# A change to a kernel

A Trainium2 kernel in Tile. Each change is traced through the code before it is run; then its result is given, and at the end why.

## The inputs

From the reference program:

~~~python
D_MODEL = 1024
BATCH = 1
SEQ = 256
DEPTH = 2
HEAD_DIM = 64
BLOCK = 128
ROPE_THETA = 10000.0
EPS = 1e-6
A_HEADS = 8
IDX_HEADS = 4
IDX_DIM = 64
TOPK_MAX = 256
B_Q_HEADS = 8
B_KV_HEADS = 2
WINDOW = 128
C_HEADS = 8
A_WIDTH = A_HEADS * HEAD_DIM
B_WIDTH = B_Q_HEADS * HEAD_DIM
B_KV_WIDTH = B_KV_HEADS * HEAD_DIM
C_WIDTH = C_HEADS * HEAD_DIM
SPLIT_SIZES = (
    A_WIDTH, A_WIDTH, A_WIDTH, A_WIDTH,
    IDX_HEADS * IDX_DIM, IDX_DIM, IDX_HEADS,
    B_WIDTH, B_KV_WIDTH, B_KV_WIDTH, B_WIDTH,
    C_WIDTH, C_WIDTH, C_WIDTH, C_WIDTH,
    D_MODEL, D_MODEL, D_MODEL,
)
D_IN = int(sum(SPLIT_SIZES))
SPLIT_OFFSETS = [int(o) for o in np.cumsum(SPLIT_SIZES)[:-1]]
CTX_LEN = 256
GRID_W = 64
N_MIXERS = 4
GROUP_W = D_MODEL // N_MIXERS
D_MIX = GROUP_W * N_MIXERS
HG_DK = 64
HG_DV = 64
HG_HEADS = GROUP_W // HG_DV
HG_CHUNK = 64
GA_HEADS = GROUP_W // HEAD_DIM
GA_KV = GA_HEADS // 2
DF_V = 64
DF_QK = DF_V // 2
DF_HEADS = GROUP_W // DF_V
WN_KV = WN_HEADS // 2
def setup_inputs(seed=0):
    out = dict(first_inputs(seed))
    for name, value in second_inputs(seed + 1).items():
        if name != "x":
            out[name + "_2"] = value
    return out
def setup_inputs(seed=0):
    import zlib
    import numpy as np
    out = dict(_drawn_inputs(seed))
    spreads = {}
    factors = {'norm_g': 8.0,
     'b_ada': 7.13,
     'sinks': 8.0,
     'w_br_a': 3.265,
     'w_br_b': 3.764,
     'final_g': 2.832,
     'ctx_2': 4.631,
     'b_ada_2': 8.0,
     'hg_lb_logits_2': 8.0,
     'hg_norm_g_2': 45.002,
     'ga_q_norm_g_2': 8.0,
     'ga_k_norm_g_2': 22.012,
     'df_lambda_2': 8.0,
     'df_subln_g_2': 64.0,
     'wn_sink_2': 64.0}
    for name, (base, spread) in spreads.items():
        noise = np.random.default_rng([zlib.crc32(name.encode()), seed]).standard_normal(out[name].shape)
        drawn = base * np.exp(spread * noise) if base else spread * noise
        out[name] = __import__('jax').numpy.asarray(drawn.astype(out[name].dtype))
    for name, factor in factors.items():
        out[name] = (out[name] * factor).astype(out[name].dtype)
    return out
~~~

## The kernel

This version passes the check below. Parts that the changes do not touch are left out, as marked.

~~~python
import math
from collections import deque
from contextlib import ExitStack
import concourse.bass as bass
import concourse.tile as tile
from concourse import mybir
F32 = mybir.dt.float32
F32R = mybir.dt.float32r
BF = mybir.dt.bfloat16
U8 = mybir.dt.uint8
AF = mybir.ActivationFunctionType
OP = mybir.AluOpType
# ... lines 13 to 20 left out
OFF1 = dict(aq=0, ak=512, av=1024, ag=1536, idx=2048, bq=2372, bkv=2884, bg=3140,
# ... lines 22 to 25 left out
def _flat(t):
    n = len(t.shape)
    ax = "abcd"[:n - 1]
    return t.rearrange("p " + " ".join(ax) + " -> p (" + " ".join(ax) + ")")
_CF = (("cfill", (128,)), ("ctri", (128,)), ("cs64", (2, 2, 64)),
       ("cs32", (2, 2, 32)), ("dmask", (4,)))
# ... lines 32 to 37 stand in the diff
    def __getitem__(self, i):
        _, k = i[:2]
        if isinstance(k, int):
            return self.ts[k // 4][(i[0], k % 4) + tuple(i[2:])]
        h = k.start // 4
        return self.ts[h][(i[0], slice(k.start - 4 * h, k.stop - 4 * h)) + tuple(i[2:])]
    def parts(self):
        return [(t, slice(4 * h, 4 * h + 4)) for h, t in enumerate(self.ts)]
# ... lines 46 to 52 stand in the diff
        pool = lambda name, bufs, **k: ctx.enter_context(tc.tile_pool(name=name, bufs=bufs, **k))
        self.const = pool("const", 1)
        self.keep = pool("keep", 1)
        self.wr = pool("wr", 3)
        self.wh = pool("wh", 4)
        self.wl = pool("wl", 4)
        self.wk = pool("wk", 2)
        self.dram = pool("dram", 1, space=bass.MemoryType.DRAM)
        ps = bass.MemoryType.PSUM
        self.pj = pool("pj", 3, space=ps)
        self.lg = pool("lg", 2, space=ps)
        self.tr = pool("tr", 2, space=ps)
        self.py = pool("py", 1, space=ps)
        self.bg = deque()
        self.due = self.rate = 0.0
        self.spare = None
        self.nspare = 0
    def K(self, name, shape, dt=F32, tag=None):
        return self.keep.tile(shape, dt, name=name, tag=tag or name)
    def W(self, name, shape, dt=F32, tag=None):
        tag = tag or name
# ... lines 74 to 81 stand in the diff
        self.nc.tensor.matmul(o, l, r, start=start, stop=stop, skip_group_check=True)
    def T(self, o, i):
        n = i.shape[0]
        self.nc.tensor.transpose(o, i, self.ident[:n, :n])
    def split(self, h, l, x, eng="s"):
        if eng == "s":
            self.nc.scalar.activation(h, x, AF.Copy)
# ... lines 89 to 91 left out
    def load_consts(self):
        nc, I, C = self.nc, self.I, self.const
        cols = C.tile([128, _COLS], F32, name="cols")
        nc.sync.dma_start(out=cols, in_=I["cols"])
        self.colB, self.colA = cols[:, 24:120], cols[:, 120:188]
        self.sel4 = C.tile([128, 128], F32, name="sel4")
        self.ones = C.tile([128, 128], F32, name="ones")
        self.mhalf = C.tile([128, 8], F32, name="mhalf")
        self.cs = C.tile([128, 8, 32], F32, name="cs")
        nc.vector.memset(self.cs, 0.0)
        th = self.W("cth", [128, 24], tag="af")
        nc.scalar.activation(th, cols[:, :24], AF.Tanh, scale=0.5)
        for j in range(3):
            o = 8 * j
            nc.vector.scalar_tensor_tensor(self.cs[:, :, j], th[:, o:o + 8], 1.0, cols[:, o:o + 8],
# ... lines 107 to 116 left out
    def more_consts(self):
        nc, I, C, V = self.nc, self.I, self.const, self.nc.vector
# ... lines 119 to 124 left out
        for t, o, n in ((rows, 0, 280), (dfl, 280, 256)):
            src = I["rows"][o:o + n]
            nc.sync.dma_start(out=t, in_=bass.AP(tensor=src.tensor, offset=src.offset, ap=[[0, 128], [1, n]]))
        self.sink1, self.sink2, self.gq, self.gk = rows[:, :16], rows[:, 16:24], rows[:, 24:152], rows[:, 152:280]
        o = 0
        for name, shape in _CF:
# ... lines 131 to 137 left out
        for name, shape, dt in _CB:
# ... lines 139 to 149 left out
        self.nsink2 = C.tile([128, 8], F32, name="nsink2")
# ... lines 151 to 155 left out
        V.tensor_reduce(sm, pr, axis=AX.X, op=OP.add)
# ... lines 157 to 180 left out
        V.tensor_tensor(self.fA, self.fB, lbs, op=OP.add)
    def raw(self, ap, k0, c0, n, spare=False):
# ... lines 183 to 190 left out
    def wtile(self, ap, c0, n=256, kt=8, pre=None):
        hs, ls = [], []
        for k in range(0, kt, 4):
            r = pre[k // 4] if pre else self.raw(ap, k, c0, n)
            h = self.wh.tile([128, 4, 256], F32R, name="wh", tag="wh")
            l = self.wl.tile([128, 4, 256], F32R, name="wl", tag="wl")
            self.split(h[:, :, :n], l[:, :, :n], r[:, :, :n])
            hs.append(h)
            ls.append(l)
        return tuple(lambda k, c=slice(0, n), t=t: t[k // 4][:, k % 4, c] for t in (hs, ls))
# ... lines 201 to 205 left out
    def fill(self, n, tags):
        keep, self.spare = self.spare, tags
        for _ in range(min(n, len(self.bg))):
            self.bg.popleft()()
        self.spare = keep
    def proj_tok(self, w, n, u):
        p = self.P(self.pj, [128, 2, 256])
        for t in range(2):
            ts = slice(t * 128, t * 128 + 128)
            for k in range(8):
                for i, (a, b) in enumerate(((0, 0), (1, 0), (0, 1))):
                    self.mm(p[:, t, :n], u[a][:, k, ts], w[b](k), start=k == 0 and i == 0,
                            stop=k == 7 and i == 2)
        return p
    def proj_ch(self, w, u, kt=8):
        p = self.P(self.pj, [128, 2, 256])
        for j in range(2):
            cs = slice(j * 128, j * 128 + 128)
            for k in range(kt):
                for i, (a, b) in enumerate(((0, 0), (1, 0), (0, 1))):
                    self.mm(p[:, j, :], w[b](k, cs), u[a][:, k, :], start=k == 0 and i == 0,
                            stop=k == kt - 1 and i == 2)
        return p
    def ada(self, l, blk):
# ... lines 230 to 233 left out
        mod = self.const.tile([128, 24, nv], F32, name=f"mod{blk}{l}")
        def load(n):
            return [self.raw(wa, k, n * 256, 256, True) for k in (0, 4)]
        def job(n, ws=None):
            ws = ws or load(n)
            bias = self.colB[:, 48 * (blk - 1) + 24 * l:48 * (blk - 1) + 24 * l + 24]
            p = self.P(self.pj, [128, 512])
# ... lines 241 to 247 stand in the diff
                self.T(pc[:, j].rearrange("p g v -> p (g v)"), sb[:, 128 * j:128 * j + 128])
            r = self.W("adar", [128, 2, nv])
            nc.vector.tensor_reduce(r, pc[:, :, :, v0:v0 + nv].rearrange("p j g v -> p j v g"), axis=AX.X, op=OP.add)
            nc.vector.scalar_tensor_tensor(mod[:, 2 * n:2 * n + 2, :], r, 0.5,
                                           bias[:, 2 * n:2 * n + 2][:, :, None].to_broadcast([128, 2, nv]),
                                           op0=OP.mult, op1=OP.add)
        return mod, [lambda ws=None, n=n: job(n, ws) for n in range(12)], load
    def chan_sum(self, x, square=False):
        p = self.P(self.lg, [128, 512])
        for k in range(8):
            if square and k % 2 == 0:
                q = self.W("th", [128, 2, 256])
# ... lines 260 to 262 left out
        sb = self.W("cs", [128, 256])
        self.nc.scalar.activation(sb, p[:, :256], AF.Copy)
        return sb
    def mean_row(self, x):
        sb = self.chan_sum(x)
        p = self.P(self.lg, [128, 512])
        self.mm(p[:, :256], self.sel4, sb)
        return p[:, :256]
    def rstd_row(self, x, eps):
        V = self.nc.vector
        sb = self.chan_sum(x, True)
        p = self.P(self.lg, [128, 512])
        for t in range(2):
            self.mm(p[:, 256 + t:257 + t], sb[:, 128 * t:128 * t + 128], self.sel4[:, 0:1])
        c = self.W("rc", [128, 2])
# ... lines 278 to 293 left out
    def rope(self, dst, src, H, cs, D=64, axial=False, dup=False):
        V = self.nc.vector
        n = H * D
        src = src[:, :, :n]
# ... lines 298 to 322 left out
    def tok_to_ch(self, dst, src, scale=1.0, n=2):
# ... lines 324 to 328 left out
    def probs(self, hs, L, logits, nm, ss, nsink=None):
        nc = self.nc
        nh = len(hs)
        p = self.P(self.lg, [128, nh, L])
# ... lines 333 to 335 left out
        nc.vector.tensor_reduce(nmx, p, axis=AX.X, op=OP.max, negate=True)
        if nsink is not None:
            nc.vector.tensor_tensor(nmx, nmx, nsink[:, sl], op=OP.min)
        e = self.W("pe", [128, nh, L])
        for j, h in enumerate(hs):
            nc.scalar.activation(e[:, j, :], p[:, j, :], AF.Exp, bias=nm[:, h:h + 1], accum_out=ss[:, h:h + 1])
        return e
    def p_times_v(self, e, hs, L, y, v):
        nst = L // 128
        p = self.P(self.tr, [128, 4, 128])
        ef = e.rearrange("p h (s c) -> p (h s) c", c=128)
        nb = ef.shape[1]
        for b in range(nb):
            self.T(p[:, b, :], ef[:, b, :])
        pt = self.W("pt", [128, 4, 128])
        self.nc.scalar.activation(pt[:, :nb], p[:, :nb], AF.Copy)
        for j, h in enumerate(hs):
            for s in range(nst):
                self.mm(y[:, h, :], pt[:, j * nst + s, :], v(h, s), start=s == 0, stop=s == nst - 1)
    def softmax_scale(self, nm, ss, H, sink=None):
        nc = self.nc
        if sink is not None:
            es = self.W("es", [128, 8])[:, :H]
            nc.vector.tensor_tensor(es, nm, sink, op=OP.add)
            nc.scalar.activation(es, es, AF.Exp)
            nc.vector.tensor_tensor(ss, ss, es, op=OP.add)
# ... lines 362 to 371 stand in the diff
        nc = self.nc
        th = self.W("th", [128, 2, 256])
        nc.scalar.activation(th, p, AF.Tanh, scale=0.5)
        nc.vector.scalar_tensor_tensor(dst, th, 1.0, p, op0=OP.add, op1=OP.mult)
    def affine_split(self, h, l, x, scale, bias, r=None):
        V = self.nc.vector
        for k in range(8):
            t = self.W("af", [128, 256])
            if r is None:
# ... lines 381 to 385 left out
    def block1(self, l, xT, mod, pre):
        nc, V, A = self.nc, self.nc.vector, self.nc.scalar
        wi = self.I["w_in"][l]
        r = self.rstd_row(xT, EPS)
        g1 = self.W("g1", [128, 8])
        for n in range(0, 8, 2):
            V.scalar_tensor_tensor(g1[:, n:n + 2], mod[:, 8 + n:10 + n, 0], 1.0,
                                   self.colA[:, 8 + 8 * l + n:10 + 8 * l + n], op0=OP.add, op1=OP.mult)
        u = self.pair("u", ("uh", "ul"))
        self.affine_split(u[0], u[1], xT, g1, mod[:, 0:8, 0], r)
        if l == 1:
            self.fill(4, ["a4", "a5", "a6", "g1", "g2", "g3", "t3a", "t3b"])
        def tiles(nm, n):
            for i in range(n):
                yield i, self.wtile(wi, OFF1[nm] + 256 * i)
                self.after_tile()
        f2 = lambda t: t.rearrange("p t h d -> p t (h d)")
        iqT = self.K("iqT", [128, 3, 256], tag="s3")
        iws = self.K("iws", [128, 2, 4])
        w = self.wtile(wi, OFF1["idx"], pre=pre.get("idx"))
        ro = self.W("ro", [128, 2, 4, 64])
# ... lines 407 to 410 left out
        def qk_a(w, dst, sc):
            ro = self.W("ro", [128, 2, 4, 64])
# ... lines 413 to 418 left out
        ro = self.W("ro", [128, 2, 4, 64])
# ... lines 420 to 424 left out
        for t in range(2):
            L = 128 * (t + 1)
            S = self.W("score", [128, 256])[:, :L]
# ... lines 428 to 457 left out
        def gate(m):
            for i, w in tiles(m + "g", 2):
                self.gate_silu(gT[m][:, 2 * i:2 * i + 2], self.proj_ch(w, u))
# ... lines 461 to 475 left out
        for i, w in tiles("bq", 2):
            ro = self.W("ro", [128, 2, 4, 64])
            self.rope(ro, self.proj_tok(w, 256, u), 4, self.cs1)
            self.tok_to_ch(bqT[:, 2 * i:2 * i + 2], f2(ro), 0.125)
        for i, w in tiles("bkv", 1):
            p = self.proj_tok(w, 256, u)
            A.activation(bv, p[:, :, 128:256], AF.Copy)
            ro = self.W("ro", [128, 2, 4, 64])
            self.rope(ro.rearrange("p t (h a) d -> p t h a d", a=2), p, 2, self.cs1, dup=True)
            self.tok_to_ch(bkT, f2(ro))
        ysB = self.causal_softmax(8, ("n1", "t2"), bqT, lambda h: bkT[64 * (h % 2):64 * (h % 2) + 64, h // 4],
# ... lines 487 to 489 left out
                                  sink=self.sink1[:, 8 * l:8 * l + 8], nsink=self.nsink1[:, 8 * l:8 * l + 8])
# ... lines 491 to 493 left out
        for mi, m in enumerate("acb"):
# ... lines 495 to 499 left out
            for n in range(4):
                cs = slice(2 * n, 2 * n + 2)
# ... lines 502 to 510 left out
        g4 = self.W("g4", [128, 8])
# ... lines 512 to 526 left out
    def weights_t(self, e, hs, L, nm, ss, sink=None):
# ... lines 528 to 543 left out
        pt = self.W("pt", [128, 4, 128])
        nc.scalar.activation(pt[:, :nb], p[:, :nb], AF.Copy)
        return pt
    def causal_softmax(self, H, tags, qT, kT, v, mask, sink=None, nsink=None):
        ys = []
        for t in range(2):
            L = 128 * (t + 1)
            nh, nst = 512 // L, t + 1
            nm, ss = self.stat("nm"), self.stat("ss")
# ... lines 553 to 576 left out
    def stick(self, qT, kT, v, g, Y):
        nc, V, A = self.nc, self.nc.vector, self.nc.scalar
# ... lines 579 to 617 left out
        V = self.nc.vector
# ... lines 619 to 630 left out
    def residual(self, n, r, g, b, name):
        V = self.nc.vector
        if g is not None:
            ag = self.W("mg", [128, 8])
            V.tensor_scalar(ag, g, ALPHA, None, op0=OP.mult)
        if b is not None:
            ab = self.W("mb", [128, 8])
            V.tensor_scalar(ab, b, ALPHA, None, op0=OP.mult)
        for k in range(8):
            if r is None:
# ... lines 641 to 643 left out
            if b is not None:
# ... lines 645 to 649 left out
    def norm_layer(self, x):
        V = self.nc.vector
        s = self.mean_row(x)
        for k in range(0, 8, 2):
            V.scalar_tensor_tensor(x[:, k:k + 2], s[:, None, :].to_broadcast([128, 2, 256]), -1.0 / 1024,
                                   x[:, k:k + 2], op0=OP.mult, op1=OP.add)
        return self.rstd_row(x, LN_EPS)
    def forget(self, l, d, p, FT, KT):
        V = self.nc.vector
        th = self.W("th", [128, 2, 256])
        self.nc.scalar.activation(th, p, AF.Tanh, scale=0.5)
        for c in range(2):
            i = 2 * d + c
# ... lines 663 to 669 stand in the diff
            cmp_ = self.W("gc", [128, 2, 2, 2, 32])
            ks = self.W("kc", [128, 2, 256])
            V.tensor_tensor(ks, KT[:, 0], KT[:, 1], op=OP.add)
        def rhs(h, t0, w, b):
            a = QT[64 * (h % 2):64 * (h % 2) + 64, 0, h // 2, t0:t0 + 1]
            return _ap(QT, a, [[2 * b, w // (2 * b)], [512 + b, 2], [1, b]])
        def small(lhs, rh, first, mask):
            for a in range(2):
# ... lines 678 to 684 left out
                if first:
                    A.activation(cmp_[:, a], p, AF.Copy)
                else:
                    V.copy_predicated(cmp_[:, a].rearrange("p c t n -> p (c t) n"),
                                      mask[:, None, :].to_broadcast([128, 4, 32]),
                                      p.rearrange("p c t n -> p (c t) n"))
        def diag_view(a, base, st):
            return _ap(att, att[:, 0, a, 0, base:base + 1], [[256, 2], [st, 2], [1, 128]])
        if out:
            small(ks, lambda h, t0: QT[64 * (h % 2):64 * (h % 2) + 64, 0, h // 2, t0:t0 + 32], True, None)
            V.tensor_tensor(QT[:, 1], QT[:, 0], FT[:, 1], op=OP.mult)
            V.tensor_tensor(QT[:, 0], QT[:, 0], FT[:, 0], op=OP.mult)
        for lev in range(8):
            b = 1 << lev
            if out and b < 128:
                kc = self.W("kc", [128, 2, 256])
                A.activation(_ap(kc, kc, [[b, 2], [2 * b, 256 // b], [1, b]]),
# ... lines 702 to 730 left out
            if out:
                q = _ap(QT, QT, [[512 + b, 2], [2 * b, nb], [1, b]])
                V.tensor_tensor(q, q, _ap(FT, FT[:, 0, 0, b:b + 1], [[512 - b, 2], [2 * b, nb], [0, b]]), op=OP.mult)
            k = _ap(KT, KT, [[512 + b, 2], [2 * b, nb], [1, b]])
            V.tensor_tensor(k, k, _ap(FT, FT[:, 1, 0, b:b + 1], [[-(512 + b), 2], [2 * b, nb], [0, b]]), op=OP.mult)
            if lev < 7:
                f = _ap(FT, FT, [[2 * b, 2 * nb]])
                V.tensor_tensor(f, f, _ap(FT, FT[:, 0, 0, b:b + 1], [[2 * b, 2 * nb]]), op=OP.mult)
        ns = None
        if state:
            kt = self.K("ktok", [128, 4, 2, 128], tag="a4")
            for c in range(4):
                if c % 2 == 0:
                    p = self.P(self.tr, [128, 2, 2, 128])
                for t in range(2):
                    self.T(p[:, c % 2, t], KT[:, c // 2, c % 2, 128 * t:128 * t + 128])
                if c % 2:
                    A.activation(kt[:, c - 1:c + 1], p, AF.Copy)
            ns = self.K("S0", [128, 4, 128], tag="b2")
            V.memset(ns, 0.0)
            p = self.P(self.tr, [128, 4, 128])
            for c in range(4):
                for t in range(2):
                    self.mm(p[:, c], kt[:, c, t], v(t, c % 2), start=t == 0, stop=t == 1)
            for a in range(2):
# ... lines 756 to 762 stand in the diff
            if S0 is not None:
                for d in range(2):
                    for ct in range(2):
                        self.mm(y[:, t, 2 * ct:2 * ct + 2], QT[:, 1 - d, ct, 128 * t:128 * t + 128],
                                S0[:, 2 * d + ct], start=first, stop=False)
                        first = False
            for h in range(4):
                for s in range(2):
                    self.mm(y[:, t, h], att[:, s, h % 2, h // 2, 128 * t:128 * t + 128],
                            v(s, h // 2)[:, 64 * (h % 2):64 * (h % 2) + 64], start=first, stop=h == 3 and s == 1)
                    first = False
        y = y.rearrange("p t h d -> p (t h) d")
# ... lines 775 to 788 stand in the diff
            nm, ss = self.stat("nm"), self.stat("ss")
            pts = {}
            for hs in ([[0, 2], [1, 3]] if nh == 2 else [[h] for h in range(4)]):
                def logits(p):
                    for j, h in enumerate(hs):
                        b = 64 * (h % 2)
                        self.mm(p[:, j, :], qT[b:b + 64, h // 2, t * 128:t * 128 + 128],
                                kT[b:b + 64, h // 2, k0:k0 + L], start=j == 0, stop=masks is None)
                    if masks is not None:
                        m, st = masks[t]
                        self.mm(p[:, :, 128 * st:128 * st + 128], self.identb, m, start=False, stop=True)
                e = self.probs(hs, L, logits, nm, ss, nsink)
                pt = self.weights_t(e, hs, L, nm, ss, sink)
                for j, h in enumerate(hs):
                    pts[h] = pt[:, j * nst:j * nst + nst]
                if h % 2:
                    for c in range(h // 2 if nh == 1 else 0, h // 2 + 1):
                        for s in range(nst):
# ... lines 807 to 816 stand in the diff
        for t in range(2):
            nm, ss = self.stat("nm"), self.stat("ss")
            for h in range(4):
                qz = self.W("qz", [128, 2, 128])
                ct = h // 2
                mo = 2 * (h % 2)
                V.tensor_tensor(qz, qT[:, ct:ct + 1, t * 128:t * 128 + 128].to_broadcast([128, 2, 128]),
                                self.dmask[:, mo:mo + 2, None].to_broadcast([128, 2, 128]), op=OP.mult)
                es = []
                for ms in ([[0], [1]] if L == 512 else [[0, 1]]):
                    def logits(p):
                        for j, m in enumerate(ms):
                            self.mm(p[:, j, :], qz[:, m], kT[:, ct, k0:k0 + L])
                    e = self.probs([2 * h + m for m in ms], L, logits, nm, ss)
                    es += [e[:, j, :] for j in range(len(ms))]
                c = self.W("dc", [128, 1])
                V.reciprocal(c, ss[:, 2 * h + 1:2 * h + 2])
                V.scalar_tensor_tensor(c, ss[:, 2 * h:2 * h + 1], self.nlam[:, l:l + 1], c, op0=OP.mult, op1=OP.mult)
                V.scalar_tensor_tensor(es[0], es[1], c, es[0], op0=OP.mult, op1=OP.add)
                self.p_times_v(es[0][:, None, :], [0], L, y[:, 4 * t + h:4 * t + h + 1], lambda _, s, h=h: v(h, s))
            V.reciprocal(r[:, 4 * t:4 * t + 4], ss[:, 0:8:2])
        sq = self.sumsq(y)
        V.tensor_tensor(sq, sq, r, op=OP.mult)
# ... lines 840 to 861 stand in the diff
        for g in (self.gq, self.gk):
            t = self.W("csg", [128, 2, 2, 64])
            gl = g[:, 64 * l:64 * l + 64]
            gs = gl.rearrange("p (b a d) -> p b a d", b=2, a=2)[:, :, ::-1, :]
            for tt in range(2):
                V.tensor_tensor(t[:, tt, 0], self.cs64[:, tt, 0], gl, op=OP.mult)
                V.tensor_tensor(t[:, tt, 1].rearrange("p (b a d) -> p b a d", b=2, a=2),
                                self.cs64[:, tt, 1].rearrange("p (b a d) -> p b a d", b=2, a=2), gs, op=OP.mult)
            out.append(t)
        return out
    def block2(self, l, R, H, mod, context_done):
        nc, V, A = self.nc, self.nc.vector, self.nc.scalar
        wi = self.I["w_in_2"][l]
        st = ("c", "x")
        qs = st if l == 0 else ("x",)
        si = {"x": 0, "c": 1}
        key = {s: slice(256 * si[s], 256 * si[s] + 256) for s in st}
        k0L = {"x": (0, 512), "c": (256, 256)}
        f2 = lambda t: t.rearrange("p t h d -> p t (h d)")
# ... lines 881 to 889 stand in the diff
            self.after_tile()
        def gate(m):
            streams(self.wtile(wi, 2816 + 256 * m), qs, lambda s, w: self.gate_silu(
                G[s][:, 2 * m:2 * m + 2], self.proj_ch(w, H[s])))
        def mixer_a(ss):
            for s in ss:
                FT[s], KT[s] = (self.K(n + s, [128, 2, 2, 256], tag=tag[n + s]) for n in ("FT", "KT"))
                ai[s] = self.K("ai" + s, [128, 2, 256], tag=tag["ai" + s])
                QT[s] = self.K("QT" + s, [128, 2, 2, 256], tag=tag["QT" + s]) if s in qs else None
            for d in range(2):
                streams(self.wtile(wi, 512 + 256 * d), ss, lambda s, w: self.forget(
                    l, d, self.proj_ch(w, H[s]), FT[s], KT[s]))
            q = [s for s in ss if s in qs]
            if q:
                streams(self.wtile(wi, 0), q, lambda s, w: self.gate_silu(QT[s][:, 0], self.proj_ch(w, H[s])))
# ... lines 905 to 912 stand in the diff
            A.activation(xn, p[:, :, :n], AF.Copy)
            sq = self.W("th", [128, 2, 256])[:, :, :n]
            A.activation(sq, xn, AF.Square)
            r = self.W("rec", [128, 8])[:, :2 * H_]
            V.tensor_reduce(r, sq.rearrange("p t (h d) -> p t h d", d=64), axis=AX.X, op=OP.add)
            self.rstd_small(r, r)
            V.tensor_tensor(xn.rearrange("p t (h d) -> p t h d", d=64), xn.rearrange("p t (h d) -> p t h d", d=64),
                            r.rearrange("p (t h) -> p t h", t=2)[:, :, :, None].to_broadcast([128, 2, H_, 64]),
                            op=OP.mult)
            return xn
        def q_b(s, w):
            xn = normed(self.proj_tok(w, 256, H[s]), 4)
            ro = self.W("ro", [128, 2, 4, 64])
            if s == "x":
                self.rope(ro, xn, 4, csq, axial=True)
            else:
                V.tensor_tensor(ro, xn.rearrange("p t (h d) -> p t h d", d=64),
                                self.gq[:, None, None, 64 * l:64 * l + 64].to_broadcast([128, 2, 4, 64]), op=OP.mult)
            self.tok_to_ch(qB[:, si[s]], f2(ro), 0.125)
        def kv_b(s, w):
            p = self.proj_tok(w, 256, H[s])
            A.activation(vB[:, 2 * si[s]:2 * si[s] + 2], p[:, :, 128:], AF.Copy)
            xn = normed(p, 2)
            ro = self.W("ro", [128, 2, 4, 64])
            rk = ro.rearrange("p t (k a) d -> p t k a d", a=2)
            if s == "x":
                self.rope(rk, xn, 2, csk, axial=True, dup=True)
            else:
                for t in range(2):
                    V.tensor_tensor(rk[:, t], xn[:, t].rearrange("p (k d) -> p k d", k=2)[:, :, None]
                                    .to_broadcast([128, 2, 2, 64]),
                                    self.gk[:, None, None, 64 * l:64 * l + 64].to_broadcast([128, 2, 2, 64]), op=OP.mult)
            self.tok_to_ch(kB[:, :, key[s]], f2(ro))
# ... lines 946 to 953 stand in the diff
            if s == "x":
                self.rope(f2(ro).rearrange("p t (h d) -> p t h d", d=32), p, 8, self.cs32, D=32, axial=True)
            else:
                A.activation(f2(ro), p, AF.Copy)
            self.tok_to_ch(dst, f2(ro))
# ... lines 959 to 966 stand in the diff
            if s == "x":
                self.rope(ro, p, 4, self.cs64, axial=True)
            else:
                A.activation(f2(ro), p, AF.Copy)
            self.tok_to_ch(qD[:, si[s]], f2(ro), 0.125)
        def kv_d(s, w):
            p = self.proj_tok(w, 256, H[s])
            A.activation(vD[:, 2 * si[s]:2 * si[s] + 2], p[:, :, 128:], AF.Copy)
            ro = self.W("ro", [128, 2, 4, 64])
            rk = ro.rearrange("p t (k a) d -> p t k a d", a=2)
            if s == "x":
                self.rope(rk, p, 2, self.cs64, axial=True, dup=True)
            else:
                for t in range(2):
                    A.activation(rk[:, t], p[:, t, :128].rearrange("p (k d) -> p k d", k=2)[:, :, None]
                                 .to_broadcast([128, 2, 2, 64]), AF.Copy)
            self.tok_to_ch(kD[:, :, key[s]], f2(ro))
# ... lines 984 to 1006 stand in the diff
                w = self.wtile(self.I["w_out_2"][l], 256 * n)
                p = self.proj_ch(w, Y)
                for j in range(2):
                    k = 2 * n + j
                    V.scalar_tensor_tensor(X[:, k], p[:, j], g2[:, k, si[s]:si[s] + 1], X[:, k],
# ... lines 1012 to 1063 stand in the diff
def build(ctx, tc, I, out, dbg=None):
    N = Net(ctx, tc, I, out, dbg)
    nc = N.nc
    def flush(left=0):
        while len(N.bg) > left:
            N.bg.popleft()()
    N.load_consts()
    mod, jobs, load = N.ada(0, 1)
    N.spare = ["t3a", "t3b", "a1", "a2", "a3", "a4", "a5", "a6", "a7", "g1", "g2", "g3", "t1"]
    ws = {0: load(0)}
    N.ident = N.const.tile([128, 128], F32, name="ident")
    nc.sync.dma_start(out=N.ident, in_=I["ident"])
    ws[4] = load(4)
    xT = N.K("xT", [128, 8, 256])
    nc.sync.dma_start(out=xT, in_=I["x"])
# ... lines 1079 to 1081 left out
    pre = {"idx": [N.raw(N.I["w_in"][0], k, OFF1["idx"], 256) for k in (0, 4)]}
    t = N.K("pre", [128, 8, 256], tag="t2")
    for k in (0, 4):
        nc.sync.dma_start(out=t[:, k:k + 4], in_=N.I["w_in"][0][k * 128:k * 128 + 512, :256].rearrange(
            "(k p) n -> p k n", p=128))
    pre["aq"] = [t[:, 0:4], t[:, 4:8]]
    t = N.K("pre", [128, 8, 68], tag="n2")
    nc.sync.dma_start(out=t, in_=N.I["w_in"][0][:, OFF1["idx"] + 256:OFF1["idx"] + 324].rearrange(
        "(k p) n -> p k n", p=128))
    pre["iw"] = [t[:, 0:4], t[:, 4:8]]
    N.load_cs1()
    N.spare = ["t3a", "t3b"]
    N.bg.extend(jobs[8:])
    for l in range(2):
        nmod, jobs, _ = N.ada(1, 1) if l == 0 else N.ada(0, 2)
        N.bg.extend(jobs)
        N.rate = 0.32 if l == 0 else 0.2
        N.due = -2.0 if l == 0 else 0.0
# ... lines 1100 to 1106 stand in the diff
    def stream(l, s, x, r, g, b, mod):
        H[s] = N.pair("h" + s, {"x": ("uh", "ul"), "c": ("t1", "t2")}[s])
        sc, bi = N.mod_cols(g, b, mod, 0 if s == "x" else 1)
        N.affine_split(H[s][0], H[s][1], x, sc, bi, r)
        if s == "x" or l == 0:
            R[s] = N.residual(x, r, g, b, f"res{s}{l}")
    stream(0, "c", X, None, None, None, mod)
    stream(0, "x", xT, N.rstd_row(xT, EPS), N.colA[:, 0:8], None, mod)
    nmod, jobs, _ = N.ada(1, 2)
    N.bg.extend(jobs)
    N.rate = 0.8
    ln = lambda l: (N.colA[:, 24 + 8 * l:32 + 8 * l], N.colA[:, 40 + 8 * l:48 + 8 * l])
# ... lines 1119 to 1125 stand in the diff
    g, b = ln(1)
    for k in range(8):
        nc.vector.scalar_tensor_tensor(xT[:, k], xT[:, k], g[:, k:k + 1], r, op0=OP.mult, op1=OP.mult)
        nc.scalar.activation(xT[:, k], xT[:, k], AF.Identity, bias=b[:, k:k + 1])
        nc.sync.dma_start(out=out[:, k], in_=xT[:, k])
_INS = ["w_ada", "w_in", "w_br_a", "w_br_b", "w_br_c", "w_out", "w_in_2", "w_out_2", "w_ada_2"]
def _arrays(inputs):
# ... lines 1133 to 1135 left out
    col = lambda n: inputs[n].reshape(-1, 128).T
    twice = lambda n: np.concatenate([inputs[n].T, inputs[n].T], 0)
# ... lines 1138 to 1179 left out
def kernel(**inputs):
# ... lines 1181 to 1185 left out
    I = {n: nc.dram_tensor(n, a.shape, mybir.dt.from_np(a.dtype), kind="ExternalInput").ap()
# ... lines 1187 to 1193 left out
~~~

## The check

Each version is built for the chip and then run in the instruction-level simulator with its race detector on. The run must end, and the outputs must be finite and agree with the reference within bounds. A version can fail by a data race, a semaphore race, a deadlock, NaN or inf, wrong values, a read of memory that it has not written, or a refusal by the build. The simulator fills memory that was never written with NaN and refuses most reads of bytes that still belong to an earlier tile. Tile gives a tile its slot at its first write; tiles of one tag take their slots in the order in which the code first writes them, while other ready work may be reordered; a deadlock over slots is found when the kernel is built.

## Change 1, to the kernel above

~~~diff
--- before.py
+++ after.py
@@ -32,6 +32,7 @@
 _COLS = 188
 _CB = (("identb", (128,), BF), ("bandm", (3, 128), BF), ("gmask", (5, 32), U8), ("gmask32", (128,), U8),
        ("gmask64", (128,), U8))
+ORDER = ("aSsqkvBbpCDgFcdO", "eSKfsqkvbpcdg")
 class Halves:
     def __init__(self, ts):
         self.ts = ts
@@ -46,7 +47,7 @@
 def _parts(t):
     return t.parts() if isinstance(t, Halves) else [(t, slice(0, 8))]
 class Net:
-    BUFS = {"th": 3, "pe": 3, "ro": 2, "rt2": 1, "pt": 4, "rstd": 1, "score": 1, "adas": 1, "cs": 1, "rc": 1, "g1": 1, "g2": 1, "g4": 1}
+    BUFS = {"th": 3, "pe": 3, "ro": 2, "rt2": 1, "pt": 3, "kc": 1, "gc": 1, "rstd": 1, "score": 1, "cs": 1, "rc": 1, "g1": 1, "g2": 1, "g4": 1}
     def __init__(self, ctx, tc, I, out, dbg=None):
         self.tc, self.nc, self.I, self.out = tc, tc.nc, I, out
         self.dbg = dbg or (lambda *a: None)
@@ -74,8 +75,8 @@
         return self.wk.tile(shape, dt, name=name, tag=tag, bufs=self.BUFS.get(tag))
     def P(self, pool, shape, dt=F32):
         return pool.tile(shape, dt, name="ps")
-    def halves(self, name):
-        return Halves([self.K(name + t, [128, 4, 256], tag=t) for t in ("t3a", "t3b")])
+    def halves(self, name, tags):
+        return Halves([self.K(name, [128, 4, 256], tag=t) for t in tags])
     def pair(self, name, tags):
         return tuple(self.K(name + s, [128, 8, 256], F32R, tag=t) for s, t in zip("hl", tags))
     def mm(self, o, l, r, start=True, stop=True):
@@ -241,7 +242,7 @@
             for k in range(8):
                 g = 32 * (k % 4)
                 self.mm(p[g:g + 32, :256], self.cs[:, k, :], ws[k // 4][:, k % 4, :], start=k < 4, stop=k >= 4)
-            sb = self.W("adas", [128, 256])
+            sb = self.W("adas", [128, 256], tag="score")
             nc.scalar.activation(sb, p[:, :256], AF.Copy)
             pc = self.P(self.tr, [128, 2, 4, 32])
             for j in range(2):
@@ -362,10 +363,9 @@
         r = self.W("rec", [128, 8])[:, :H]
         nc.vector.reciprocal(r, ss)
         return r
-    def y_scale(self, y, r, H, tag=None):
-        ysb = self.K("ys", [128, H, 64], tag=tag) if tag else self.W("ysb", [128, H, 64])
-        self.nc.vector.tensor_tensor(ysb, y, r[:, :, None].to_broadcast([128, H, 64]), op=OP.mult)
-        return ysb
+    def y_scale(self, y, r, ys):
+        self.nc.vector.tensor_tensor(ys.rearrange("p (h d) -> p h d", d=64), y,
+                                     r[:, :, None].to_broadcast([128, 8, 64]), op=OP.mult)
     def stat(self, name):
         return self.W(name, [128, 8])
     def gate_silu(self, dst, p):
@@ -663,7 +663,7 @@
             V.tensor_scalar(FT[:, 1 - d, c], th[:, c], self.fB[:, l, i:i + 1], self.fA[:, l, i:i + 1],
                             op0=OP.mult, op1=OP.add)
         V.tensor_scalar(KT[:, d], FT[:, 1 - d], -0.5, 0.5, op0=OP.mult, op1=OP.add)
-    def gla(self, FT, KT, QT, out, state, S0, v, atag, ytag):
+    def gla(self, FT, KT, QT, out, state, S0, v, atag, ys):
         nc, V, A = self.nc, self.nc.vector, self.nc.scalar
         if out:
             att = self.K("att", [128, 2, 2, 2, 256], tag=atag)
@@ -756,7 +756,7 @@
                 r = slice(64 * a, 64 * a + 64)
                 A.activation(ns[r, :, r], p[r, :, r], AF.Copy)
         if not out:
-            return None, ns
+            return ns
         y = self.P(self.py, [128, 2, 4, 64])
         for t in range(2):
             first = True
@@ -775,14 +775,15 @@
         ss = self.sumsq(y)
         r = self.W("rec", [128, 8])
         self.rstd_small(r, ss)
-        return self.y_scale(y, r, 8, ytag), ns
+        self.y_scale(y, r, ys())
+        return ns
     def sumsq(self, y):
         sq = self.W("th", [128, 8, 64])
         self.nc.scalar.activation(sq, y, AF.Square)
         ss = self.W("ssq", [128, 8])
         self.nc.vector.tensor_reduce(ss, sq, axis=AX.X, op=OP.add)
         return ss
-    def gqa(self, qT, kT, k0, L, v, ytag, masks=None, sink=None, nsink=None):
+    def gqa(self, qT, kT, k0, L, v, ys, masks=None, sink=None, nsink=None):
         nh, nst = 512 // L, L // 128
         y = self.P(self.py, [128, 2, 256])
         for t in range(2):
@@ -807,10 +808,8 @@
                             for a in range(2):
                                 self.mm(y[64 * a:64 * a + 64, c, 128 * t:128 * t + 128], v(c, s),
                                         pts[2 * c + a][:, s], start=s == 0, stop=s == nst - 1)
-        ys = self.K("ys", [128, 2, 256], tag=ytag)
-        self.nc.scalar.activation(ys, y, AF.Copy)
-        return ys
-    def diff(self, l, qT, kT, k0, L, v, ytag):
+        self.nc.scalar.activation(ys().rearrange("p (c n) -> p c n", c=2), y, AF.Copy)
+    def diff(self, l, qT, kT, k0, L, v, ys):
         V = self.nc.vector
         y = self.P(self.py, [128, 8, 64])
         r = self.W("rec", [128, 8])
@@ -840,22 +839,19 @@
         V.tensor_tensor(sq, sq, r, op=OP.mult)
         self.rstd_small(sq, sq)
         V.tensor_tensor(r, r, sq, op=OP.mult)
-        return self.y_scale(y, r, 8, ytag)
-    def finish2(self, ys, g, gain=None):
+        self.y_scale(y, r, ys())
+    def finish2(self, ys, g, chan, gain):
         V = self.nc.vector
-        if len(ys.shape) == 3 and ys.shape[2] == 256:
-            V.tensor_tensor(g, ys, g, op=OP.mult)
+        if chan:
+            V.tensor_tensor(g, ys.rearrange("p (c n) -> p c n", c=2), g, op=OP.mult)
             return
         p = self.P(self.tr, [128, 2, 2, 128])
-        src = ys.rearrange("p (t h) d -> p t (h d)", t=2)
+        src = ys.rearrange("p (t n) -> p t n", t=2)
         for j in range(2):
             for t in range(2):
                 self.T(p[:, j, t], src[:, t, 128 * j:128 * j + 128])
         p = p.rearrange("p j t n -> p j (t n)")
-        if gain is None:
-            V.tensor_tensor(g, p, g, op=OP.mult)
-        else:
-            V.scalar_tensor_tensor(g, p, gain, g, op0=OP.mult, op1=OP.mult)
+        V.scalar_tensor_tensor(g, p, gain, g, op0=OP.mult, op1=OP.mult)
     def qk_gain(self, l):
         V = self.nc.vector
         out = []
@@ -881,9 +877,17 @@
         csq, csk = self.qk_gain(l)
         G, ys, FT, KT, QT, ai, S0 = {}, {}, {}, {}, {}, {}, {}
         tag = dict(FTc="a4", KTc="a5", QTc="a6", aic="n1", atc="at", FTx="a1", KTx="a2", QTx="a3", aix="b1", atx="xT",
-                   kB="g1", vB="s3", kC="g3", Ax="a1", Bx="a5", Cx="a3", Dx="a2", Ac="a6", Bc="a4", Cc="at", Dc="b1")
+                   kB="g1", vB="s3", kC="g3", qD="t3a", kD="t3b", vD="n1", Ac="a6", Ax="a1", Bc="w1", Bx="w1", Cc="at",
+                   Dc="at", Cx="a3", Dx="a3")
         if l == 1:
-            tag.update(FTc="t3a", KTc="t3b", kB="a6", vB="at", kC="a4")
+            tag.update(FTc="t3a", KTc="t3b", kB="a6", vB="at", kC="a4", qD="g3", vD="w2")
+        pairs = {}
+        def out_tile(m, s):
+            t = tag[m + s]
+            if t not in pairs:
+                pairs[t] = iter(self.K("ys", [128, 2, 512], tag=t)[:, i] for i in range(2))
+            ys[m, s] = next(pairs[t])
+            return ys[m, s]
         def streams(w, ss, act):
             for s in ss:
                 act(s, w)
@@ -905,8 +909,9 @@
             streams(self.wtile(wi, 256), ss, lambda s, w: A.activation(
                 ai[s], self.proj_tok(w, 256, H[s]), AF.Copy))
         def scan(s):
-            ys["A", s], S0[s] = self.gla(FT[s], KT[s], QT[s], s in qs, s == "c", S0["c"] if s == "x" else None,
-                                         lambda tt, c: ai[s][:, tt, 128 * c:128 * c + 128], tag["at" + s], tag["A" + s])
+            S0[s] = self.gla(FT[s], KT[s], QT[s], s in qs, s == "c", S0["c"] if s == "x" else None,
+                             lambda tt, c: ai[s][:, tt, 128 * c:128 * c + 128], tag["at" + s],
+                             lambda: out_tile("A", s))
         def normed(p, H_):
             n = 64 * H_
             xn = self.W("th", [128, 2, 256])[:, :, :n]
@@ -946,8 +951,8 @@
         def mixer_b(s):
             k0, L = k0L[s]
             vo = 2 * si[s]
-            ys["B", s] = self.gqa(qB[:, si[s]], kB, k0, L,
-                                  lambda c, q: vB[:, vo + q, 64 * c:64 * c + 64], tag["B" + s])
+            self.gqa(qB[:, si[s]], kB, k0, L,
+                     lambda c, q: vB[:, vo + q, 64 * c:64 * c + 64], lambda: out_tile("B", s))
         def qk_c(s, w, dst):
             p = self.proj_tok(w, 256, H[s])
             ro = self.W("ro", [128, 2, 4, 64])
@@ -959,8 +964,8 @@
         def mixer_c(s):
             k0, L = k0L[s]
             vo = 2 * si[s]
-            ys["C", s] = self.diff(l, qC[:, si[s]], kC, k0, L, lambda h, q: vC[:, vo + q, 64 * h:64 * h + 64],
-                                   tag["C" + s])
+            self.diff(l, qC[:, si[s]], kC, k0, L, lambda h, q: vC[:, vo + q, 64 * h:64 * h + 64],
+                      lambda: out_tile("C", s))
         def q_d(s, w):
             p = self.proj_tok(w, 256, H[s])
             ro = self.W("ro", [128, 2, 4, 64])
@@ -984,23 +989,23 @@
         def mixer_d(s):
             k0, L = k0L[s]
             vo = 2 * si[s]
-            ys["D", s] = self.gqa(qD[:, si[s]], kD, k0, L,
-                                  lambda c, q: vD[:, vo + q, 64 * c:64 * c + 64], tag["D" + s],
-                                  masks=[(self.bandm[:, 1], 1), (self.bandm[:, 2], 0)] if s == "x" else None,
-                                  sink=self.sink2[:, 4 * l:4 * l + 4], nsink=self.nsink2[:, 4 * l:4 * l + 4])
+            self.gqa(qD[:, si[s]], kD, k0, L,
+                     lambda c, q: vD[:, vo + q, 64 * c:64 * c + 64], lambda: out_tile("D", s),
+                     masks=[(self.bandm[:, 1], 1), (self.bandm[:, 2], 0)] if s == "x" else None,
+                     sink=self.sink2[:, 4 * l:4 * l + 4], nsink=self.nsink2[:, 4 * l:4 * l + 4])
         sub = self.W("sub", [128, 1])
         V.tensor_scalar(sub, self.colA[:, 58 + l:59 + l], 1.0 - self.lam_init[l], None, op0=OP.mult)
         gains = {"A": self.colA[:, 56 + l:57 + l], "B": None, "C": sub, "D": None}
         def finish(s):
             for i, m in enumerate("ABCD"):
-                self.finish2(ys[m, s], G[s][:, 2 * i:2 * i + 2], gains[m])
-        g2 = self.W("g2", [128, 8, 2])
-        V.tensor_scalar(g2, mod[:, 16:24], 0.5, None, op0=OP.mult)
+                self.finish2(ys[m, s], G[s][:, 2 * i:2 * i + 2], m in "BD", gains[m])
         def output(s):
+            g2 = self.W("g2", [128, 8, 2])
+            V.tensor_scalar(g2, mod[:, 16:24], 0.5, None, op0=OP.mult)
             Y = self.pair("y" + s, {"x": ("uh", "ul"), "c": ("t1", "t2")}[s])
             for k in range(0, 8, 2):
                 self.split(Y[0][:, k:k + 2], Y[1][:, k:k + 2], G[s][:, k:k + 2])
-            X = self.K("Xx", [128, 8, 256], tag="xT") if s == "x" else self.halves("X")
+            X = self.K("Xx", [128, 8, 256], tag="xT") if s == "x" else self.halves("X", ("a2", "g1"))
             for t, ks in _parts(X):
                 nc.sync.dma_start(out=t, in_=R[s][:, ks])
             for n in range(4):
@@ -1012,52 +1017,54 @@
                                            op0=OP.mult, op1=OP.add)
                 self.after_tile()
             return X, self.norm_layer(X)
-        first = [("c", "x")] if l == 0 else [("c",), ("x",)]
         qB = self.K("qB", [128, 2, 2, 256], tag="a7")
         kB = self.K("kB", [128, 2, 512], tag=tag["kB"])
         vB = self.K("vB", [128, 4, 128], tag=tag["vB"])
-        for ss in first:
-            mixer_a(ss)
+        T = {}
+        def need(n, shape, t):
+            if n not in T:
+                T[n] = self.K(n, shape, tag=t)
+            return T[n]
+        def proj_b(ss):
             q = [s for s in ss if s in qs]
             if q:
                 streams(self.wtile(wi, 1024), q, q_b)
             streams(self.wtile(wi, 1280), ss, kv_b)
-            for s in ss:
-                scan(s)
-            if ss == ("c",):
-                kC = self.K("kC", [128, 2, 512], tag=tag["kC"])
-                streams(self.wtile(wi, 1792), ss, lambda s, w: qk_c(s, w, kC[:, :, key[s]]))
-        qC = self.K("qC", [128, 2, 2, 256], tag="g2")
-        if l == 0:
-            kC = self.K("kC", [128, 2, 512], tag=tag["kC"])
-        vC = self.K("vC", [128, 4, 256], tag="n2")
-        streams(self.wtile(wi, 1536), qs, lambda s, w: qk_c(s, w, qC[:, si[s]]))
-        streams(self.wtile(wi, 1792), first[-1], lambda s, w: qk_c(s, w, kC[:, :, key[s]]))
-        streams(self.wtile(wi, 2048), st, lambda s, w: A.activation(
-            vC[:, 2 * si[s]:2 * si[s] + 2], self.proj_tok(w, 256, H[s]), AF.Copy))
-        for s in qs:
-            mixer_b(s)
-        qD = self.K("qD", [128, 2, 2, 256], tag="a7")
-        kD = self.K("kD", [128, 2, 512], tag="g1")
-        vD = self.K("vD", [128, 4, 128], tag="s3")
-        streams(self.wtile(wi, 2304), qs, q_d)
-        streams(self.wtile(wi, 2560), st, kv_d)
-        self.spare = None
-        if l == 0:
-            mixer_c("c")
-            mixer_d("c")
-        else:
-            mixer_c("x")
-            mixer_d("x")
-        for s in qs:
-            G[s] = self.K("Gx", [128, 8, 256], tag="xT") if s == "x" else self.halves("G")
-        for m in range(4):
-            gate(m)
-        if l == 0:
-            finish("c")
-            mixer_c("x")
-            mixer_d("x")
-            context_done(*output("c"))
+        def keys_c(ss):
+            nonlocal kC
+            kC = need("kC", [128, 2, 512], tag["kC"])
+            streams(self.wtile(wi, 1792), ss, lambda s, w: qk_c(s, w, kC[:, :, key[s]]))
+        def queries_c():
+            nonlocal qC
+            qC = need("qC", [128, 2, 2, 256], "g2")
+            streams(self.wtile(wi, 1536), qs, lambda s, w: qk_c(s, w, qC[:, si[s]]))
+        def values_c():
+            nonlocal vC
+            vC = need("vC", [128, 4, 256], "n2")
+            streams(self.wtile(wi, 2048), st, lambda s, w: A.activation(
+                vC[:, 2 * si[s]:2 * si[s] + 2], self.proj_tok(w, 256, H[s]), AF.Copy))
+        def proj_d():
+            nonlocal qD, kD, vD
+            qD = self.K("qD", [128, 2, 2, 256], tag=tag["qD"])
+            kD = self.K("kD", [128, 2, 512], tag=tag["kD"])
+            vD = self.K("vD", [128, 4, 128], tag=tag["vD"])
+            streams(self.wtile(wi, 2304), qs, q_d)
+            streams(self.wtile(wi, 2560), st, kv_d)
+        def gates(ms):
+            for s in qs:
+                if s not in G:
+                    G[s] = self.K("Gx", [128, 8, 256], tag="xT") if s == "x" else self.halves("G", ("a4", "a5"))
+            for m in ms:
+                gate("ABCD".index(m))
+        qC = kC = vC = qD = kD = vD = None
+        steps = dict(a=lambda: (mixer_a(("c", "x")), proj_b(("c", "x"))), e=lambda: (mixer_a(("c",)), proj_b(("c",))),
+                     f=lambda: (mixer_a(("x",)), proj_b(("x",))), S=lambda: scan("c"), s=lambda: scan("x"),
+                     q=queries_c, k=lambda: keys_c(qs), K=lambda: keys_c(("c",)), v=values_c, p=proj_d,
+                     B=lambda: mixer_b("c"), b=lambda: mixer_b("x"), C=lambda: mixer_c("c"), c=lambda: mixer_c("x"),
+                     D=lambda: mixer_d("c"), d=lambda: mixer_d("x"), g=lambda: gates("ABCD"), h=lambda: gates("AB"),
+                     i=lambda: gates("CD"), F=lambda: finish("c"), O=lambda: context_done(*output("c")))
+        for step in ORDER[l]:
+            steps[step]()
         finish("x")
         self.dbg(f"Gx{l}", G["x"])
         return output("x")
@@ -1100,7 +1107,7 @@
         N.block1(l, xT, mod, pre if l == 0 else {})
         flush(4)
         mod = nmod
-    X = N.halves("cT")
+    X = N.halves("cT", ("t3a", "t3b"))
     for t, ks in X.parts():
         nc.sync.dma_start(out=t, in_=I["ctx_2"][:, ks])
     H, R = {}, {}
@@ -1119,7 +1126,8 @@
     def context_done(x, r):
         flush()
         stream(1, "c", x, r, *ln(0), nmod)
-    N.fill(4, ["a7", "g1", "g2", "g3"])
+    N.spare = None
+    N.fill(2, ["a7", "g1", "g2", "g3"])
     x, r = N.block2(0, R, H, mod, context_done)
     stream(1, "x", x, r, *ln(0), nmod)
     xT, r = N.block2(1, R, H, nmod, None)
~~~

### Trace

1. The diff, hunk by hunk.
 - `ORDER` is new: layer 0 runs "aSsqkvBbpCDgFcdO", layer 1 "eSKfsqkvbpcdg".
 - `BUFS`: "pt" 4 to 3, "kc" and "gc" set to 1, "adas" removed; the ada tile moves to tag "score".
 - `halves` takes its tags: cT in t3a/t3b, X in a2/g1, G in a4/a5.
 - `y_scale`, `gla`, `gqa` and `diff` write into a view obtained by calling `ys()`.
 - `finish2` takes `chan` and always uses `gain` otherwise.
 - The tag table changes: qD t3a, kD t3b, vD n1, Ac a6, Ax a1, Bc and Bx w1, Cc and Dc at, Cx and Dx a3; layer 1 overrides some.
 - `pairs` and `out_tile` hand out two [128, 512] views per tag.
 - `g2` moves into `output`; the steps become closures; `N.fill(2, ...)` follows `N.spare = None`.

2. "pt" with 3 slots. For L=512, nh is 1: h=0 and h=1 each make a pt, and at odd h both are consumed, so two are held. For L=256, nh is 2, hs are [0,2] and [1,3], again two held. `p_times_v` holds one at a time. Three slots cover this.

3. "kc" with 1 slot: `ks` is read by the first `small`, then each level writes a new `kc`. Is an older one read after a newer one's write? The printed uses are the call `small(ks, ...)` before the loop and one `kc` per level; the level bodies are partly left out. "gc" has one `cmp_` per `gla` call in the printed lines.

4. "adas" in "score": both are [128, 256] fp32, 1024 bytes per partition. In `job`, the tile is written by an activation and read by two transposes at once. The score loop in `block1` is partly left out, so whether a job falls inside it cannot be formed from the printed lines.

5. Operand shapes. `y_scale` views a [128, 512] slice as (8, 64), matching y. `gqa` views it as (2, 256), matching [128, 2, 256]. `finish2` for "BD" multiplies (2, 256) by G's two columns; A and C always have a gain (a colA column, or `sub`), so dropping the `None` branch loses nothing. G is SBUF and p is the only PSUM tensor input there.

6. The allocator of outputs:
 `pairs[t] = iter(self.K("ys", [128, 2, 512], tag=t)[:, i] for i in range(2))`
 `ys[m, s] = next(pairs[t])`
 When does `self.K` run? A generator expression evaluates only its outermost iterable, `range(2)`, at creation. The element expression, which includes the `self.K(...)` call, is evaluated on each `next`. So the first `next` makes a tile and yields `[:, 0]`; the second makes a second tile and yields its `[:, 1]`. The two outputs do not share one tile: they are two tiles of one tag in `self.keep = pool("keep", 1)`, with a single slot.

7. Where are two requests made on one tag? In layer 0: A/c takes a6 once and A/x takes a1 once, so these are harmless. Step "B" takes w1 with i=0. Step "b" takes w1 with i=1, a second tile. "C" and "D" do the same on at, and "c" and "d" on a3.

8. First collision, w1. `mixer_b("c")` ends with `activation(ys()..., y, Copy)`, the first write of tile w1-1. Its reader is `finish("c")` in step "F", through `V.tensor_tensor(g, ys..., g)`. `mixer_b("x")` ends with the first write of w1-2. It needs the slot of w1-1, so it must follow the `finish2` of B/c. That read comes later in the code, but different engines and reordering are possible. Can the read run first?

9. What `finish2` of B/c needs: G["c"][:, 2:4], produced by `gate(1)` through `gate_silu`. That writes `th = self.W("th", [128, 2, 256])` before its product. Tag "th" has 3 slots, and its tiles are first written in code order. Between "b" and "g" in the order stand "C" and "D". Step "C" calls `diff`, whose `sumsq(y)` allocates `sq` with tag "th" and writes it from y. So the gate's th may not be first written until the th of `diff("c")` is.

10. What `diff("c")` needs: `y = self.P(self.py, [128, 8, 64])`, and `self.py = pool("py", 1, space=ps)` has one bank's slot. The previous py tile is the y of `mixer_b("x")`, released only when its last reader is done. That last reader is the activation which writes w1-2.

11. The ring closes: the activation into w1-2 waits for the release of w1-1; that waits for `finish2` of B/c; that waits for the gate's th; that waits in tag order for the th of `diff("c")`; that waits for a py slot held by the y of `mixer_b("x")`; that waits for the activation into w1-2. Could spare slots open it? py and keep have one slot each, and the extra th slots do not help because the order of first writes is fixed.

12. Does the same hold for at? C/c writes at-1 and D/c needs at-2 in the same slot, with the reader of at-1 in "F". `finish2` of C/c lies behind the gates and takes a tr tile. This is a second place of the same kind, met after w1.

13. Could an earlier step of layer 0 fail? "a" writes FT, KT, ai and QT for both streams under eight distinct tags. "S" asks for ktok on a4, after c's FT; the reads of FT come before it. A/c takes a6 after QT's last matmul, and `ys()` is called after the sum of squares. "s" takes A/x on a1, which holds FTx, already read. att for x sits in xT; the x stream's residual and split are read earlier. q, k and v use g2, g3 and n2. Nothing printed there closes a ring.

14. Sizes: a [128, 2, 512] fp32 tile is 4096 bytes, equal to the a-tags' [128, 2, 2, 256] and below att's 8192. Who else uses w1 is in lines left out; that does not bear on the ring. A total of space cannot be formed.

15. Weighing: the ring on w1 depends only on code order, one-slot pools and the lazy generator element, so no schedule avoids it. It would be met while the kernel is being built, before any value is computed. The forecast is a deadlock over slots in layer 0 of `block2`, at the write of B/x.

Verdict before the run: it deadlocks (chance of passing: 3 in 100).

### Result

The version deadlocked.

~~~text
DeadlockException: Deadlock detected!
Tile g2_12460 (needed by I-12461, InstTensorScalarPtr from kernel.py::1004) is waiting for a slot of tag 'g2' (without tag= or offset=, a tile's tag is its name) of pool 'wk' (bufs=1); all of that tag's slots are held by g2_12049.
Tile ys_10458 (needed by I-10459, InstActivation from kernel.py::811) is waiting for a slot of tag 'w1' of pool 'keep' (bufs=1); all of that tag's slots are held by ys_10299.
Tile ps_10769 (needed by I-10791, InstMatmult from kernel.py::83) is waiting for a slot of tag 'ps' (without tag= or offset=, a tile's tag is its name) of pool 'py' (bufs=1); all of that tag's slots are held by ps_10301.
Tile pt_10849 (needed by I-10850, InstActivation from kernel.py::352) is waiting for a slot of tag 'pt' (without tag= or offset=, a tile's tag is its name) of pool 'wk' (bufs=3); all of that tag's slots are held by pt_10789, pt_10809, pt_10829.
Tile ps_10889 (needed by I-10890, InstMatmult from kernel.py::86) is waiting for a slot of tag 'ps' (without tag= or offset=, a tile's tag is its name) of pool 'tr' (bufs=2); all of that tag's slots are held by ps_10846, ps_10869.
Tile ps_11007 (needed by I-11008, InstMatmult from kernel.py::83) is waiting for a slot of tag 'ps' (without tag= or offset=, a tile's tag is its name) of pool 'lg' (bufs=2); all of that tag's slots are held by ps_10951, ps_10974.
Tile pe_10956 (needed by I-10957, InstActivation from kernel.py::342) is waiting for a slot of tag 'pe' (without tag= or offset=, a tile's tag is its name) of pool 'wk' (bufs=3); all of that tag's slots are held by pe_10882, pe_10902, pe_10922.
Tile qz_11665 (needed by I-11666, InstTensorTensor from kernel.py::822) is waiting for a slot of tag 'qz' (without tag= or offset=, a tile's tag is its name) of pool 'wk' (bufs=2); all of that tag's slots are held by qz_11611, qz_11638.
[cut]
~~~

## Trying a fix

Steps 6 to 11 found this: ys_10458 (B/x, line 811) waits on w1 held by ys_10299 (B/c), and ps_10769 waits on py held by ps_10301. `self.K` must run once per tag, outside the generator; that also mends step 12's at and a3. The message is cut.

~~~diff
--- before.py
+++ after.py
@@ -886,5 +886,6 @@
             t = tag[m + s]
             if t not in pairs:
-                pairs[t] = iter(self.K("ys", [128, 2, 512], tag=t)[:, i] for i in range(2))
+                pair = self.K("ys", [128, 2, 512], tag=t)
+                pairs[t] = iter([pair[:, i] for i in range(2)])
             ys[m, s] = next(pairs[t])
             return ys[m, s]
~~~

B/c and B/x become two halves of one w1 tile, so the write of B/x needs no release and the py tile can be freed; the pairs on at and a3 follow. Each shared tile now lives until its second reader, and w1 until `finish("x")`. No printed use of these tags falls inside those spans. Left-out uses of w1 and the "score" slot remain the risks, since this deadlock could have hidden them. Chance of passing: 87 in 100.

The patched version passed the check.

The run confirms that allocating the pair once lets the build finish and the values pass; the patched version was not run on a chip. The patch cures the fault for the check and gives up nothing of the change. The try's claim that this "also mends" `at` and `a3` is not shown: each tag loses its second tile, but the printed lines show no ring there, and no run tested them alone. No other printed place needs mending.

## Why change 1 failed

Python evaluates a generator's element expression on each `next`, so the one-slot `keep` pool was asked for a second tile while the first still had a reader to come; on `w1` that reader lay behind the write into the second tile, through the order of `th` and the one `py` slot. The slot rule comes from the stated check. Before the change the outputs had separate tags in layer 0, `Bc="a4"` and `Bx="a5"` among them, so no output waited for another's reader. Two disjoint halves of one tile restore that freedom.

On a chip. The build stops while the instructions are being ordered, so no program exists and nothing reaches a chip.

The trace in hindsight. Step 6 decided it, and steps 8 to 11 followed the ring that the message shows for `w1` and `py`. Some statements are inexact and one is unsupported; none changes the finding. Step 1 lists `Ac`, `Ax`, `Cc` and `Cx` among the tag changes, but the diff leaves these four tags as they were. Step 3: "one `kc` per level"; the condition `if out and b < 128` gives one on 7 of the 8 levels, and none at b = 128. Step 12 is right that `at` is asked for twice, but "a second place of the same kind" is unsupported: after "D" the printed lines of the gates and `finish("c")` ask for no `py` slot, so the gates and the `finish2` of C/c need not wait for the write of D/c, and no ring on `at` alone is shown. In the patched version one tile serves both halves there too. Its pass settles the doubts on `kc`, the `score` tag and space for the simulator. Steps 3, 4 and 14 rested partly on left-out lines.

To carry over. When a change packs two results into one tile handed out lazily, check how often the allocating call runs: in a generator expression the element expression runs on each `next`, so a one-slot tag may be asked for twice before its first holder is read. That deadlocks when the first holder's reader itself waits, directly or through other slots, for the write into the second.
